# A change to a kernel

A Trainium2 kernel in Tile. Each change is traced through the code before it is run; then its result is given, and at the end why.

## The inputs

From the reference program:

~~~python
D_MODEL = 1024
BATCH = 1
SEQ = 512
DEPTH = 2
MLA_HEADS = 4
MLA_Q_LORA = 384
MLA_KV_LORA = 256
MLA_NOPE_DIM = 128
MLA_ROPE_DIM = 64
MLA_V_DIM = 128
MLA_WIDTH = MLA_HEADS * MLA_V_DIM
ROPE_THETA = 10000.0
Q_BLOCK = 128
MLSTM_HEADS = 4
MLSTM_HEAD_DIM = 64
MLSTM_WIDTH = MLSTM_HEADS * MLSTM_HEAD_DIM
MLSTM_CONV = 5
MLSTM_CHUNK = 64
FNET_GROUPS = 4
FNET_GROUP_DIM = 64
FNET_WIDTH = FNET_GROUPS * FNET_GROUP_DIM
MIX_WIDTH = MLA_WIDTH + MLSTM_WIDTH + FNET_WIDTH
IN_SPLITS = (MLA_Q_LORA, MLA_KV_LORA, MLA_ROPE_DIM, MLSTM_WIDTH, MLSTM_WIDTH, MLSTM_WIDTH, 4 * MLSTM_HEADS, FNET_WIDTH)
D_IN = MLA_Q_LORA + MLA_KV_LORA + MLA_ROPE_DIM + 3 * MLSTM_WIDTH + 4 * MLSTM_HEADS + FNET_WIDTH
D_FF = 2816
PLE_DIM = 256
EPS = 1e-6
kernel_name = 'hybrid_mla_mlstm_fnet_macaron_encoder'
~~~

The reference program's inputs, by name, type and shape:

~~~text
x: float32 [1, 512, 1024]
p: float32 [2, 1, 512, 256]
positions: int32 [1, 512]
ffn1_norm: float32 [2, 1024]
ffn1_w_gate: float32 [2, 1024, 2816]
ffn1_w_up: float32 [2, 1024, 2816]
ffn1_w_down: float32 [2, 2816, 1024]
mix_norm: float32 [2, 1024]
w_in: float32 [2, 1024, 1744]
mla_q_norm: float32 [2, 384]
mla_w_uq: float32 [2, 384, 768]
mla_kv_norm: float32 [2, 256]
mla_w_ukv: float32 [2, 256, 1024]
mlstm_conv_w: float32 [2, 5, 256]
mlstm_conv_b: float32 [2, 256]
mlstm_w_q: float32 [2, 4, 64, 64]
mlstm_w_k: float32 [2, 4, 64, 64]
mlstm_i_bias: float32 [2, 2, 4]
mlstm_f_bias: float32 [2, 2, 4]
mlstm_head_norm: float32 [2, 256]
mlstm_skip: float32 [2, 256]
fnet_w: float32 [2, 4, 64, 64]
fnet_b: float32 [2, 256]
w_out: float32 [2, 1024, 1024]
ffn2_norm: float32 [2, 1024]
ffn2_w_gate: float32 [2, 1024, 2816]
ffn2_w_up: float32 [2, 1024, 2816]
ffn2_w_down: float32 [2, 2816, 1024]
ple_gate_norm: float32 [2, 1024]
ple_w_gate: float32 [2, 1024, 1024]
ple_w_proj: float32 [2, 256, 1024]
ple_post_norm: float32 [2, 1024]
final_norm: float32 [1024]
~~~

## The kernel

This version passes the check below. Parts that the changes do not touch are left out, as marked.

~~~python
import math
from contextlib import ExitStack
import numpy as np
import concourse.bass as bass
import concourse.tile as tile
from concourse import mybir
from concourse._compat import with_exitstack
F32 = mybir.dt.float32
F32R = mybir.dt.float32r
I32 = mybir.dt.int32
AF = mybir.ActivationFunctionType
ALU = mybir.AluOpType
AX = mybir.AxisListType
P = 128
L = 2
D = 1024
T = 512
NT = T // P
NK = D // P
DFF = 2816
NF = DFF // P
QL = 384
KVL = 256
NH = 4
PLE = 256
EPS = 1e-6
HALF = T // 2
LEAD = 5
H = T // 2
PLAIN = 3
PLAIN0 = 4
GROUPS = (5, 4, 4, 4, 5)
NA = max(GROUPS) + 1
QD = 6
NB = HALF + 2
CHUNK = 8 * P
MLA_SCALE = (128 + 64) ** -0.5
_G = {}
_off = 0
for _n, _w in (("ffn1", 8), ("mix", 8), ("ffn2", 8), ("pleg", 8), ("post", 8), ("qn", 3), ("kvn", 2),
               ("cw", 10), ("cb", 2), ("hn", 2), ("skip", 2), ("fb", 2), ("ifb", 16)):
    _G[_n] = (_off, _w)
    _off += _w
GW = _off
NG = L * GW + 8
C_ID = 0
C_ID2 = C_ID + P
C_DFT = C_ID2 + 64
C_INV = C_DFT + 2 * P
C_SGN = C_INV + 1
C_N = C_SGN + 1
TWO_PI = 2.0 * math.pi
_c1 = math.floor(TWO_PI * 2 ** 9) / 2 ** 9
_c2 = math.floor((TWO_PI - _c1) * 2 ** 21) / 2 ** 21
_c3 = TWO_PI - _c1 - _c2
CH = {}
_n = 0
def _chunks(name, count):
    global _n
    CH[name] = _n
    _n += count
_chunks("slab", 4)
_chunks("f1gu", 2 * NF)
_chunks("f1d", NF)
_chunks("inN", 3)
_chunks("inT", 10)
_chunks("inF", 2)
_chunks("small", 1)
_chunks("ukvv", 1)
_chunks("uqr", 2)
_chunks("ukq", NH)
_chunks("out", 8)
_chunks("f2gu", 2 * NF)
_chunks("f2d", NF)
_chunks("proj", 2)
_chunks("gate", 8)
NCH = _n
@with_exitstack
def trunk(ctx: ExitStack, tc, xT, pT, pos, W, gains, cst, dftc, out):
    nc = tc.nc
    pools = lambda name, bufs, **kw: ctx.enter_context(tc.tile_pool(name=name, bufs=bufs, **kw))
    cp = pools("cp", 1)
    hp = pools("hp", 1)
    xp = pools("xp", 1)
    wp = pools("wp", 3)
    sp = pools("sp", 2)
    ps = pools("ps", 4, space=bass.MemoryType.PSUM)
    def bank(tag="ps"):
        return ps.tile([P, T], F32, tag=tag, name=tag)
    mm = nc.tensor.matmul
    V, S, G = nc.vector, nc.scalar, nc.gpsimd
    gv = cp.tile([P, NG], F32, name="gv")
    nc.scalar.dma_start(gv, gains)
    cs = cp.tile([P, C_N], F32, name="cs")
    nc.gpsimd.dma_start(cs, cst)
    ident = cs[:, C_ID:C_ID + P]
    ones = cp.tile([P, 1], F32, name="ones")
    V.memset(ones, 1.0)
    ident2 = cp.tile([P, 64], F32R, name="ident2")
    def late_constants():
        S.copy(ident2, cs[:, C_ID2:C_ID2 + 64])
    def gcol(l, name, i=0):
        o, _ = _G[name]
        c = l * GW + o + i
        return gv[:, c:c + 1]
    def lo_of(lo, x, hi):
        V.tensor_tensor(lo, x, hi.bitcast(F32), op=ALU.subtract)
    def split(hi, lo, x):
        S.copy(hi, x)
        lo_of(lo, x, hi)
    def stream(l, c, width=CHUNK):
        raw = wp.tile([P, width], F32, tag="wraw", name="wraw", bufs=2)
        nc.sync.dma_start(raw, W[l, c, :, 0:width])
        hi = wp.tile([P, width], F32R, tag="whi", name="whi")
        lo = wp.tile([P, width], F32R, tag="wlo", name="wlo")
        split(hi, lo, raw)
        return hi, lo
    def mm3(o, wh, wl, xh, xl, first, last):
        mm(o, wh, xh, start=first, stop=False)
        mm(o, wh, xl, start=False, stop=False)
        mm(o, wl, xh, start=False, stop=last)
    def rsqrt(y, v, n):
        s = sp.tile([P, n], I32, tag="rs_i", name="rs_i")
        V.tensor_single_scalar(s, v.bitcast(I32), 1, op=ALU.arith_shift_right)
        g = sp.tile([P, n], I32, tag="rs_g", name="rs_g")
        V.tensor_scalar(g, s, -1.0, 1597463007.0, op0=ALU.mult, op1=ALU.add)
        g = g.bitcast(F32)
        for i in range(3):
            a = sp.tile([P, n], F32, tag="rs_a", name="rs_a")
            V.scalar_tensor_tensor(a, g, -0.5, g, op0=ALU.mult, op1=ALU.mult)
            V.tensor_tensor(a, a, v, op=ALU.mult)
            t = y if i == 2 else sp.tile([P, n], F32, tag="rs_y", name="rs_y")
            V.scalar_tensor_tensor(t, a, 1.5, g, op0=ALU.add, op1=ALU.mult)
            g = t
    class Norm:
        def __init__(self, n):
            self.n, self.acc, self.sqs = n, None, []
        def square(self, x):
            if self.acc is None:
                self.acc = sp.tile([P, T], F32, tag="sqacc", name="sqacc")
                S.activation(self.acc, x, AF.Square)
                self.sqs.append(None)
            else:
                sq = sp.tile([P, T], F32, tag="sq", name="sq", bufs=1)
                S.activation(sq, x, AF.Square)
                self.sqs.append(sq)
        def sum(self):
            sq = self.sqs.pop(0)
            if sq is not None:
                V.tensor_tensor(self.acc, self.acc, sq, op=ALU.add)
        def add(self, x):
            self.square(x)
            self.sum()
        def tok(self, by=None, pt=None):
            pt = bank("pm") if pt is None else pt
            for c in range(NT):
                mm(pt[:, c:c + 1], self.acc[:, c * P:(c + 1) * P], ones, start=True, stop=True)
            var = sp.tile([P, NT], F32, tag="var", name="var")
            r = sp.tile([P, NT], F32, tag="rtok", name="rtok", bufs=4)
            if by is None:
                V.tensor_scalar(var, pt[:, 0:NT], 1.0 / self.n, EPS, op0=ALU.mult, op1=ALU.add)
            else:
# ... lines 163 to 165 left out
            rsqrt(r, var, NT)
            if by is not None:
                V.tensor_tensor(r, r, by, op=ALU.mult)
            return r
        def bc(self, r, scale=1.0, pb=None):
            pb = bank("pm") if pb is None else pb
            for c in range(NT):
                nc.tensor.transpose(pb[:, c * P:(c + 1) * P], r[:, c:c + 1].to_broadcast([P, P]), ident)
            rb = sp.tile([P, T], F32, tag="rbc", name="rbc", bufs=3)
            S.activation(rb, pb, AF.Copy, scale=scale)
            return rb
    cosT = cp.tile([P, T], F32, name="cosT")
    sinT = cp.tile([P, T], F32, name="sinT")
    def rope_tables():
        def tile(tag, dt=F32, bufs=None):
            return sp.tile([P, T], dt, tag=tag, name="rope", bufs=bufs)
        pi = tile("sq", I32, 1)
        nc.scalar.dma_start(pi, pos)
        r = tile("rbc", bufs=3)
        V.tensor_copy(r, pi)
        V.tensor_scalar(r, r, cs[:, C_INV:C_INV + 1], None, op0=ALU.mult)
        k = tile("rbc", bufs=3)
        V.tensor_scalar(k, r, 1.0 / TWO_PI, None, op0=ALU.mult)
        big = 1.5 * 2.0 ** 23
        V.tensor_scalar(k, k, big, None, op0=ALU.add)
        V.tensor_scalar(k, k, -big, None, op0=ALU.add)
        k1 = tile("sqacc")
        big1 = 1.5 * 2.0 ** 34
        V.tensor_scalar(k1, k, big1, None, op0=ALU.add)
        V.tensor_scalar(k1, k1, -big1, None, op0=ALU.add)
        k0 = tile("sqacc")
        V.tensor_tensor(k0, k, k1, op=ALU.subtract)
        for m, cc in ((k1, _c1), (k0, _c1), (k1, _c2), (k0, _c2), (k, _c3)):
            V.scalar_tensor_tensor(r, m, -cc, r, op0=ALU.mult, op1=ALU.add)
        V.tensor_scalar(r, r, math.pi, -math.pi, op0=ALU.min, op1=ALU.max)
        yield
        sn = tile("sq", bufs=1)
        S.activation(sn, r, AF.Sin)
        S.activation(r, r, AF.Sin, scale=0.5)
        yield
        V.tensor_scalar(sinT, sn, cs[:, C_SGN:C_SGN + 1], None, op0=ALU.mult)
        V.tensor_tensor(r, r, r, op=ALU.mult)
        V.tensor_scalar(cosT, r, -2.0, 1.0, op0=ALU.mult, op1=ALU.add)
        yield
    h = hp.tile([P, NK, T], F32, name="h")
    class Stage:
        def __init__(self, g):
            self.g, self.norm = g, Norm(D)
            self.hi, self.lo = [None] * NK, [None] * NK
        def chunk(self, m, norm=True):
            self.high(m, norm)
            self.low(m, norm)
        def high(self, m, norm=True):
            xh = xp.tile([P, T], F32R, tag="xh", name="xh", bufs=NK)
            S.activation(xh, h[:, m], AF.Copy, scale=self.g(m))
            self.hi[m] = xh
            if norm:
                self.norm.square(h[:, m])
        def low(self, m, norm=True):
            xl = xp.tile([P, T], F32R, tag="xl", name="xl", bufs=NK)
            V.scalar_tensor_tensor(xl, h[:, m], self.g(m), self.hi[m].bitcast(F32), op0=ALU.mult, op1=ALU.subtract)
            self.lo[m] = xl
            if norm:
                self.norm.sum()
        def tok(self):
            self.rt = self.norm.tok()
        def bc(self):
            self.rb = self.norm.bc(self.rt)
    def blocks(o, hi, lo, st, base=0, ks=range(NK)):
        for k in ks:
            b = slice((base + k) * P, (base + k + 1) * P)
            mm3(o, hi[:, b], lo[:, b], st.hi[k], st.lo[k], k == 0, k == NK - 1)
    def ffn(l, cgu, cd, st, nxt, first=False, late=False):
        with tc.tile_pool(name="ap", bufs=1) as ap, tc.manual_schedule():
            items, clock = [], [0.0]
            def item(us, run, tasks=()):
                items.append((clock[0], run, tasks))
                clock[0] += us
            def tile(tag, bufs, shape, dt=F32):
                return ap.tile([P] + shape, dt, tag=tag, name=tag, bufs=bufs)
            def qd(name="qd", dt=F32):
                return tile("qd", QD, [T], dt)
            def qa():
                return tile("qa", 4, [T])
            def pw():
                return tile("pw", 6, [2, T], F32R)
            LAST = NF - GROUPS[-1]
            acts = {}
            def act(f):
                if f not in acts:
                    acts[f] = tile("ah", NA, [T], F32R), tile("al", NA, [T], F32R)
                return acts[f]
            class Chunk:
                def __init__(self, c):
                    self.c, self.raw, self.hi, self.lo = c, None, None, None
                def load(self):
                    if self.raw is None:
                        self.raw = wp.tile([P, CHUNK], F32, tag="wraw", name="wraw", bufs=2)
                        nc.sync.dma_start(self.raw, W[l, self.c])
                def high(self, n=1):
                    if self.hi is None:
                        self.load()
                        self.hi = wp.tile([P, CHUNK], F32R, tag="whi", name="whi")
                        for i in range(n):
                            b = slice(i * CHUNK // n, (i + 1) * CHUNK // n)
                            S.copy(self.hi[:, b], self.raw[:, b])
                def low(self):
                    if self.lo is None:
                        self.high()
                        self.lo = wp.tile([P, CHUNK], F32R, tag="wlo", name="wlo")
                        lo_of(self.lo, self.raw, self.hi)
                def tasks(self, n=1, lead=12.0):
                    def prep():
                        self.high(n)
                        self.low()
                    return [(lead + 6.0, self.load), (lead, prep)]
            np0 = PLAIN0 if first else PLAIN
            Th, Tl = [], []
            xgs, ts, side = {}, {}, []
            def step():
                for x in list(side):
                    if next(x, None) is None:
                        side.remove(x)
            def gated(f):
                ps2 = pairs[f]
                t = qa()
                V.tensor_tensor(t, ps2[0], st.rb, op=ALU.mult)
                S.activation(t, t, AF.Silu)
                yield True
                V.tensor_tensor(t, ps2[1], t, op=ALU.mult)
                ah, al = act(f)
                S.copy(ah, t)
                yield True
                lo_of(al, t, ah)
            def quarters(i):
                xg = xgs[i] = tile("pw", 6, [2, T])
                for j in range(2):
                    S.activation(xg[:, j], h[:, i + 4 * j], AF.Copy, scale=st.g(i + 4 * j))
                t = ts[i] = tile("pw", 6, [4, H])
                b11, b12, b22 = xg[:, 0, 0:H], xg[:, 0, H:T], xg[:, 1, H:T]
                G.tensor_tensor(t[:, 0], b11, b12, op=ALU.subtract)
                G.tensor_tensor(t[:, 1], b22, b12, op=ALU.subtract)
            def combined(i):
                xg, t = xgs.pop(i), ts[i]
                V.scalar_tensor_tensor(t[:, 2], t[:, 0], -1.0, xg[:, 1, H:T], op0=ALU.mult, op1=ALU.subtract)
                V.scalar_tensor_tensor(t[:, 3], t[:, 2], -1.0, xg[:, 1, 0:H], op0=ALU.mult, op1=ALU.subtract)
            def combined_high(i):
                Th.append(tile("th", 4, [4, H], F32R))
                S.copy(Th[i], ts[i])
            def combined_low(i):
                Tl.append(tile("tl", 4, [4, H], F32R))
                lo_of(Tl[i], ts.pop(i), Th[i])
            def gate(f):
                side.append(gated(f))
                next(side[-1])
            pairs = []
            chunks = [Chunk(cgu + n) for n in range(2 * np0)]
            norm_bank = []
            def tok():
                norm_bank.append(bank("pm"))
                st.rt = st.norm.tok(pt=norm_bank[0])
            def bc():
                st.rb = st.norm.bc(st.rt, pb=norm_bank[0])
            def plain(n, ks=range(NK)):
                if n % 2 == 0 and 0 in ks:
                    pairs.append((bank("ps"), bank("pm")))
                blocks(pairs[n // 2][n % 2], chunks[n].hi, chunks[n].lo, st, ks=ks)
            def beside(n):
                if n + 2 < 2 * np0:
                    chunks[n + 2].high()
                if n + 1 < 2 * np0:
                    chunks[n + 1].low()
            def slabs():
                pairs.extend([(bank("ps"), bank("pm")) for _ in range(2)])
                raws, his, los = [], [], []
                half = lambda x, k: x[k // 2][:, k % 2 * T:(k % 2 + 1) * T]
                def load(k):
                    if k % 2 == 0:
                        raws.append(wp.tile([P, CHUNK], F32, tag="wraw", name="wraw", bufs=2))
                    nc.sync.dma_start(half(raws, k), W[l, CH["slab"] + k // 2, :, k % 2 * T:(k % 2 + 1) * T])
                for m in range(3):
                    nc.scalar.dma_start(h[:, m], xT[:, m])
                for k in range(4):
                    load(k)
                    if k:
                        nc.sync.dma_start(h[:, k + 2], xT[:, k + 2])
                for m in range(6, NK):
                    nc.sync.dma_start(h[:, m], xT[:, m])
                for k in range(NK):
                    if k in (2, 4):
                        load(k + 2)
                        load(k + 3)
                    if k % 2 == 0:
                        his.append(wp.tile([P, CHUNK], F32R, tag="whi", name="whi"))
                        los.append(wp.tile([P, CHUNK], F32R, tag="wlo", name="wlo"))
                    st.high(k, norm=False)
                    S.copy(half(his, k), half(raws, k))
                    st.low(k, norm=False)
                    lo_of(half(los, k), half(raws, k), half(his, k))
                    st.norm.square(h[:, k])
                    st.norm.sum()
                    if k >= 6:
                        combined_high(k - 6)
                    if k >= 4:
                        quarters(k - 4)
                    if k >= 6:
                        combined_low(k - 6)
                    if k >= 5:
                        combined(k - 5)
                    for i in range(4):
                        b = slice(i * P, (i + 1) * P)
                        mm3(pairs[i // 2][i % 2], half(his, k)[:, b], half(los, k)[:, b], st.hi[k], st.lo[k],
                            k == 0, k == NK - 1)
                    if k == 6:
                        chunks[4].high()
                chunks[4].low()
                chunks[5].high()
                tok()
            def opening(n):
                def run():
                    plain(n)
                    beside(n)
                    if n == 4:
                        combined(3)
                    if n < 6:
                        combined_high(n - 2)
                    step()
                    for f in {5: (0, 1), 6: (2,), 7: (3,)}.get(n, ()):
                        gate(f)
                    if n < 6:
                        combined_low(n - 2)
                    if n == 4:
                        bc()
                return run
            def opening2():
                for ks in (range(NK - 1), range(NK - 1, NK)):
                    plain(0, ks)
                    plain(1, ks)
                chunks[2].high()
                chunks[2].low()
                quarters(0)
                quarters(1)
                for i in range(2):
                    combined(i)
                    combined_high(i)
                for i in range(2):
                    combined_low(i)
                tok()
                chunks[3].high()
            def later(n):
                def run():
                    plain(n)
                    beside(n)
                    if n == 2:
                        quarters(2)
                        quarters(3)
                    if n in (2, 3):
                        combined(n)
                        combined_high(n)
                    step()
                    if late and n == 5:
                        step()
                    for f in (range(n - 3, n - 2), {4: (0, 1), 5: (2,)}.get(n, ()))[late]:
                        if f >= 0:
                            gate(f)
                    if n in (2, 3):
                        combined_low(n)
                    if n == 2 + late:
                        bc()
                return run
            loads = lambda n: [(18.0, chunks[n].load)]
            if first:
                item(22.4, slabs)
                for n in range(4, 2 * np0):
                    item(5.6, opening(n), loads(n))
            else:
                def prepare():
                    for n in range(2):
                        chunks[n].high()
                        chunks[n].low()
                item(11.2, opening2, [(19.0, lambda: (chunks[0].load(), chunks[1].load())), (18.0, prepare)])
                for n in range(2, 2 * np0):
                    item(5.6, later(n), loads(n))
            U = {}
            def parts(u, src):
                p = U[u]["w", src] = pw()
                S.copy(p[:, 0], U[u][src])
                lo_of(p[:, 1], U[u][src], p[:, 0])
            def load(u, name, half, add=None):
                up = W[l, cgu + 2 * u + 1]
                gate = W[l, cgu + 2 * u]
                def dma():
                    U[u][name] = qd()
                    nc.sync.dma_start(U[u][name], up[:, half * T:(half + 1) * T])
                def acc():
                    nc.gpsimd.dma_start(U[u][name], up[:, T:2 * T] if add == "A22" else gate[:, 0:T],
                                        accum_op=ALU.add)
                return [(24.0, dma), (17.0, acc)] if add else [(17.0, dma)]
            def sums(u):
                d = U[u]
                raw = d["gate"].raw
                d["S2"] = qa()
                V.tensor_tensor(d["S2"], raw[:, 0:T], d["S1"], op=ALU.add)
                d["S4"] = qa()
                V.tensor_tensor(d["S4"], raw[:, T:2 * T], d["S2"], op=ALU.add)
            def right(name):
                if name in ("B11", "B21", "B22"):
                    k0, c = {"B11": (0, 0), "B21": (4, 0), "B22": (4, H)}[name]
                    return [(st.hi[k0 + i][:, c:c + H], st.lo[k0 + i][:, c:c + H]) for i in range(4)]
                j = ("T1", "T3", "T2", "T4").index(name)
                return [(Th[i][:, j], Tl[i][:, j]) for i in range(4)]
            def product(u, o, wh, wl, name, first):
                for i, (bh, bl) in enumerate(right(name)):
                    b = slice(i * P, (i + 1) * P)
                    for j, (x, y) in enumerate(((wh, bh), (wh, bl), (wl, bh))):
                        mm(U[u][o], x[:, b], y, start=first and i + j == 0, stop=i == 3 and j == 2,
                           skip_group_check=not first)
            def small(tag):
                return tile(tag, 2, [H])
            h1, h2 = slice(0, H), slice(H, T)
            def finish(u):
                d = U[u]
                S.activation(d["g2"], d["g2"], AF.Silu)
                G.tensor_tensor(d["g2"], d["g2"], d["c22"], op=ALU.mult)
            def finish2(u):
                d = U.pop(u)
                ah, al = act(u)
                split(ah[:, h2], al[:, h2], d["g2"])
            def p1(u):
                U[u] = {"gate": Chunk(cgu + 2 * u)}
                def run():
                    d = U[u]
                    d["B"] = bank("ps")[:, 0:H]
                    hi, lo = d["gate"].hi, d["gate"].lo
                    product(u, "B", hi[:, 0:T], lo[:, 0:T], "B11", True)
                    d["g1"] = small("g1")
                    S.copy(d["g1"], d["B"])
                    step()
                return run, U[u]["gate"].tasks(2, 10.1)
            def p5(u):
                def run():
                    d = U[u]
                    d["E"] = bank("ps")[:, 0:H]
                    p = d["w", "S1"]
                    product(u, "E", p[:, 0], p[:, 1], "T1", True)
                    step()
                def prep():
                    parts(u, "S1")
                    sums(u)
                return run, load(u, "S1", 0, "A22") + [(7.0, prep)]
            def p2(u, after=None):
                def run():
                    d = U[u]
                    d["A"] = bank("pm")[:, 0:H]
                    hi, lo = d["gate"].hi, d["gate"].lo
                    product(u, "A", hi[:, T:2 * T], lo[:, T:2 * T], "B21", True)
                    V.tensor_tensor(d["g1"], d["g1"], d["A"], op=ALU.add)
                    G.tensor_tensor(d["g1"], d["g1"], st.rb[:, h1], op=ALU.mult)
                    step()
                    if after is not None:
                        finish2(after)
                return run, []
            def p6(u):
                def run():
                    d = U[u]
                    p = d["w", "S2"]
                    product(u, "B", p[:, 0], p[:, 1], "T2", False)
                    d["g2"] = small("g2")
                    S.copy(d["g2"], d["B"])
                return run, [(7.0, lambda: parts(u, "S2"))]
            def p7(u, after=None):
                def run():
                    d = U[u]
                    p = d["w", "S3"]
                    product(u, "B", p[:, 0], p[:, 1], "T3", False)
                    d["c22"] = small("c22")
                    S.copy(d["c22"], d["B"])
                    V.scalar_tensor_tensor(d["c22"], d["E"], -1.0, d["c22"], op0=ALU.mult, op1=ALU.subtract)
                    S.activation(d["g1"], d["g1"], AF.Silu)
                    if u >= LAST:
                        G.tensor_tensor(d["g1"], d["g1"], st.rb[:, h1], op=ALU.mult)
                        G.tensor_tensor(d["c22"], d["c22"], st.rb[:, h2], op=ALU.mult)
                    if after is not None:
                        finish(after)
                return run, load(u, "S3", 0, "A11") + [(7.0, lambda: parts(u, "S3"))]
            def p4(u):
                def run():
                    d = U[u]
                    p = d["w", "A22"]
                    product(u, "B", p[:, 0], p[:, 1], "T4", False)
                    V.scalar_tensor_tensor(d["g1"], d["B"], -1.0, d["g1"], op0=ALU.mult, op1=ALU.mult)
                    ah, al = act(u)
                    split(ah[:, h1], al[:, h1], d["g1"])
                return run, load(u, "A22", 1) + [(7.0, lambda: parts(u, "A22"))]
            def p3(u):
                def run():
                    d = U[u]
                    p = d["w", "S4"]
                    product(u, "E", p[:, 0], p[:, 1], "B22", False)
                    V.tensor_tensor(d["g2"], d["g2"], d["E"], op=ALU.add)
                    G.tensor_tensor(d["g2"], d["g2"], st.rb[:, h2], op=ALU.mult)
                return run, [(7.0, lambda: parts(u, "S4"))]
            pys = {}
            def flush(m, last):
                y = pys.pop(m)
                if not last:
                    py, y = y, qa()
                    V.tensor_tensor(y, py, st.rb, op=ALU.mult)
                V.scalar_tensor_tensor(h[:, m], y, 0.5, h[:, m], op0=ALU.mult, op1=ALU.add)
                if last:
                    nxt.high(m)
                    if m:
                        nxt.low(m - 1)
                    if m == NK - 1:
                        nxt.low(m)
            def down(f0, nf, pieces, last):
                ws = {}
                for m, a, b in pieces:
                    tasks, new = [], []
                    for j in range((m * nf + a) // 8, (m * nf + b - 1) // 8 + 1):
                        if j not in ws:
                            ws[j] = Chunk(cd + f0 + j)
                            tasks += ws[j].tasks(lead=8.0)
                    def run(m=m, a=a, b=b):
                        if a == 0:
                            pys[m] = bank("pm" if m % 2 or last and m < 4 else "ps")
                        for i in range(a, b):
                            w = ws[(m * nf + i) // 8]
                            c = slice((m * nf + i) % 8 * P, ((m * nf + i) % 8 + 1) * P)
                            mm3(pys[m], w.hi[:, c], w.lo[:, c], *acts[f0 + i], i == 0, i == nf - 1)
                        if b == nf:
                            flush(m, last)
                    yield 0.7 * (b - a), run, tasks
            def put(us, rt):
                item(us, *rt)
            SL = 1.434
            put(SL, p1(np0))
            put(SL, p5(np0))
            put(SL, p2(np0))
            g, f0 = 0, 0
            for u in range(np0, NF - 1):
                prev = u - 1 if u > np0 else None
                put(SL, p6(u))
                put(SL, p1(u + 1))
                put(SL, p7(u, prev))
                put(SL, p5(u + 1))
                put(SL, p4(u))
                put(SL, p2(u + 1, prev))
                put(SL, p3(u))
                if u == f0 + GROUPS[g]:
                    rope = rope_tables() if first and g == 0 else None
                    for m, x in enumerate(down(f0, GROUPS[g], [(m, 0, GROUPS[g]) for m in range(NK)], False)):
                        item(*x)
                        if rope and m in (0, 4, 6):
                            if m == 0:
                                item(0.0, late_constants)
                            item(0.0, lambda rope=rope: next(rope))
                    f0 += GROUPS[g]
                    g += 1
            u, n = NF - 1, GROUPS[g]
            order = [(0, 0, 2), (1, 0, 2), (0, 2, n - 1), (1, 2, n - 1), (2, 0, n - 1),
                     (0, n - 1, n), (1, n - 1, n), (2, n - 1, n), (3, 0, n)]
            ds = list(down(f0, n, order + [(m, 0, n) for m in range(4, NK)], True))
            put(SL, p6(u))
            item(*ds[0])
            put(SL, p7(u, u - 1))
# ... lines 632 to 640 left out
            for t0, run, _ in items:
                while tasks and tasks[0][0] <= t0:
                    tasks.pop(0)[2]()
                run()
    def mix(l, st, nxt):
        with tc.tile_pool(name="mp", bufs=1) as mp, tc.manual_schedule(engines={mybir.EngineType.PE}):
            SLOTS = {"t2": 5, "tm": 3, "w1": 6, "sx": 4, "cx": 4, "m": 8, "hs": 2, "lat": 10}
            def t2(name, tag="t2", dt=F32):
                return mp.tile([P, T], dt, tag=tag, name=name, bufs=SLOTS[tag])
            def pair(name, tag):
                return t2(name + "h", tag, F32R), t2(name + "l", tag, F32R)
            def xpair():
                return (xp.tile([P, T], F32R, tag="xh", name="xh", bufs=NK),
                        xp.tile([P, T], F32R, tag="xl", name="xl", bufs=NK))
            def inT(i, tag="ps"):
                wh, wl = stream(l, CH["inT"] + i)
                pt = bank(tag)
                blocks(pt, wh, wl, st)
                return pt
            ys = [None] * NK
            def tokens(first, n, width, after=()):
                per = -(-NK // n)
                pns = [bank() for _ in range(NT)]
                for k in range(NK):
                    if k % per == 0:
                        wh, wl = stream(l, first + k // per, width * min(per, NK - k))
                    b = slice((k % per) * width, (k % per + 1) * width)
                    for c in range(NT):
# ... lines 669 to 676 left out
            va = mp.tile([P, NT, NH, 65], F32, name="va")
            V.memset(va[:, :, :, 64:65], 1.0)
            g16 = mp.tile([P, NT, 16], F32, name="g16")
# ... lines 680 to 691 left out
            na = mp.tile([P, NT, 8], F32, name="na")
# ... lines 693 to 695 left out
            gp = mp.tile([P, NT, 2, 2, 32], F32, name="gp")
# ... lines 697 to 701 left out
            def row(name):
                return t2(name, "w1")[0:64]
# ... lines 704 to 719 left out
            mprev = mp.tile([64, NT], F32, name="mprev")
# ... lines 721 to 725 left out
            blm = mp.tile([64, NT], F32, name="blm")
            V.tensor_tensor(blm[0:32], b3[0:32, :, P - 1], m3[0:32, :, P - 1], op=ALU.subtract)
            V.tensor_tensor(blm[32:64], b3[32:64, :, 0], m3[32:64, :, 0], op=ALU.subtract)
            dec = mp.tile([64, NT], F32, name="dec")
            V.tensor_tensor(dec, blm, mprev, op=ALU.add)
            S.activation(dec, dec, AF.Exp)
            rhl = mp.tile([P, T], F32R, name="rhl")
# ... lines 733 to 741 left out
            def latent_in(pt, nm, fs, tag):
                f = t2("lat", tag)
                S.copy(f, pt)
                nm.add(pt)
                fs.append(f)
            def latent_out(fs, rb, gname):
                out = []
                for j, f in enumerate(fs):
                    V.scalar_tensor_tensor(f, f, gcol(l, gname, j), rb, op0=ALU.mult, op1=ALU.mult)
                    out.append(pair("lat", "lat"))
                    split(*out[j], f)
                return out
            def halves_swapped(src):
                rot = t2("rot")
                for q in range(4):
                    nc.scalar.dma_start(rot[32 * q:32 * q + 32], src[32 * (q ^ 1):32 * (q ^ 1) + 32])
                return rot
            def rope(src, rot):
                V.tensor_tensor(src, src, cosT, op=ALU.mult)
                V.tensor_tensor(rot, rot, sinT, op=ALU.mult)
                V.tensor_tensor(src, src, rot, op=ALU.add)
# ... lines 763 to 767 left out
            for n, z in ((1, qa), (2, qb)):
# ... lines 769 to 773 left out
                for a in range(n):
                    dst = mp.tile([P, NT, 2, 4], F32, name="col%d%d" % (n, a))
# ... lines 776 to 781 left out
            colN = mp.tile([P, NT, 2, 4], F32, name="colN")
# ... lines 783 to 789 left out
            decN = mp.tile([P, 4, NT], F32, name="decN")
# ... lines 791 to 852 left out
            warm = sp.tile([P, 1], F32, tag="mxs", name="warm", bufs=4)
            S.activation(warm, xc[1][:, 0:1], AF.Exp, scale=0.0)
            def gate_out(j):
                pt = inT(2 + j)
                s = t2("sg", "sx")
                V.tensor_tensor(s, pt, st.rb, op=ALU.mult)
                sg.append(s)
            Cst = [mp.tile([P, NT, 2, 65], F32, name="cst%d" % j) for j in range(2)]
            blk = mp.tile([P, 6, 2, 65], F32, name="blk")
            tis = mp.tile([P, 6, 2, 65], F32, name="tis")
            G.memset(blk, 0.0)
            def states(d, j):
# ... lines 865 to 869 left out
                for i, c in enumerate(order):
                    for e in range(2):
                        mm(pu[64 * e:64 * e + 64, 65 * i:65 * i + 65], kw[:, c, e], va[:, c, 2 * j + e],
                           start=True, stop=True)
                step = 1 if d == 0 else -1
                for i, c in enumerate(order):
                    u = pu[:, 65 * i:65 * i + 65]
                    if i == 0:
                        V.tensor_copy(Cst[j][:, c + step, d], u)
                    else:
                        V.scalar_tensor_tensor(Cst[j][:, c + step, d], Cst[j][:, c, d],
                                               decN[:, 2 * d + j, c:c + 1], u, op0=ALU.mult, op1=ALU.add)
            pSs, Es, hNs, hs = {}, {}, {}, []
# ... lines 883 to 895 left out
            def similar(hd):
                j, e = hd // 2, hd % 2
                er = slice(64 * e, 64 * e + 64)
                pS = pSs[hd] = bank("pm")
                for c in range(NT):
                    ts = slice(c * P, (c + 1) * P)
                    mm(pS[:, ts], kT[j][er, ts], qT[j][er, ts], start=True, stop=True)
            def decay(hd, d):
                pr = bank("ps")
                mm(pr, ident2[:, 32 * d + hd:32 * d + hd + 1].to_broadcast([P, P]), rhl, start=True, stop=True)
                E = t2("E", "tm")
# ... lines 907 to 915 left out
            def outputs(hd, d):
                j, e = hd // 2, hd % 2
                if d == 0:
                    hNs[hd] = mp.tile([P, 2, NT, 65], F32, tag="hN", name="hN", bufs=2)
# ... lines 920 to 931 left out
                den = sp.tile([P, 2, NT], F32, tag="den", name="den")
# ... lines 933 to 942 left out
            def spectral_weights():
                dh, dl = [], []
                for i in range(2):
                    raw = wp.tile([P, NT * NB], F32, tag="wraw", name="wraw", bufs=2)
                    nc.sync.dma_start(raw, dftc[i])
                    a = wp.tile([P, NT * NB], F32R, tag="whi", name="whi")
                    b = wp.tile([P, NT * NB], F32R, tag="wlo", name="wlo")
# ... lines 950 to 962 left out
            def over_time(j, i):
                pu = bank()
                for c in range(NT):
                    b = slice(c * NB, (c + 1) * NB)
                    zb = slice((c % 2) * 256 + j * P, (c % 2) * 256 + (j + 1) * P)
                    zh, zl = zs[c // 2]
                    mm3(pu[:, 0:NB], zh[:, zb], zl[:, zb], dh[i][:, b], dl[i][:, b], c == 0, c == NT - 1)
                uh, ul = pair("u", "t2" if i + j == 2 else "cx")
                split(uh[:, 0:NB], ul[:, 0:NB], pu[:, 0:NB])
                us[j, i] = uh, ul
            def over_features(j, i):
                mb = slice((2 * j + i) * P, (2 * j + i + 1) * P)
                uh, ul = us[j, i]
                pe = E2[j, i] = bank()
                mm3(pe[:, 0:NB], mhl[0][:, mb], mhl[1][:, mb], uh[:, 0:NB], ul[:, 0:NB], True, True)
            def mirrored(j):
                even, odd = E2[j, 0], E2[j, 1]
                os = t2("os")
                S.copy(os[:, 0:NB], odd[:, 0:NB])
                y = t2("yf")
                fb = gcol(l, "fb", j)
                V.scalar_tensor_tensor(y[:, 0:HALF + 1], even[:, 0:HALF + 1], fb, os[:, 0:HALF + 1],
                                       op0=ALU.add, op1=ALU.subtract)
                V.scalar_tensor_tensor(y[:, T - 1:HALF:-1], even[:, 1:HALF], fb, os[:, 1:HALF],
                                       op0=ALU.add, op1=ALU.add)
                ys[6 + j] = pair("y", "cx")
                split(*ys[6 + j], y)
            def head_norm():
                ssq = sp.tile([P, 4 * NT], F32, tag="ssq", name="ssq")
# ... lines 992 to 997 left out
                rr = sp.tile([P, 4 * NT], F32, tag="rr", name="rr")
# ... lines 999 to 1003 left out
            def gated_out(j):
                pt = bank("pm")
                for c in range(NT):
                    nc.tensor.transpose(pt[:, c * P:(c + 1) * P], hs[j][:, c * P:(c + 1) * P], ident)
                y = t2("ym", "tm")
                V.scalar_tensor_tensor(y, pt, gcol(l, "hn", j), xc[j], op0=ALU.mult, op1=ALU.add)
                V.tensor_tensor(y, y, sg[j], op=ALU.mult)
                ys[4 + j] = pair("y", "sx")
                split(*ys[4 + j], y)
            def up(wh, wl, base, src):
                pt = bank()
                for j in range(len(src)):
                    b = slice((base + j) * P, (base + j + 1) * P)
                    mm3(pt, wh[:, b], wl[:, b], src[j][0], src[j][1], j == 0, j == len(src) - 1)
                return pt
            kqs, qr, vs, probs, turned, pys = [], [], [], {}, {}, {}
            def ups(hd, w=None):
                wh, wl = w or stream(l, CH["ukq"] + hd, 640)
                k, q = xpair(), xpair()
                split(*k, up(wh, wl, 0, ck))
                split(*q, up(wh, wl, 2, cq))
                kqs.append((k, q))
            def rotary(i):
                wh, wl = stream(l, CH["uqr"] + i, 384)
                pt = up(wh, wl, 0, cq)
                f = t2("f")
                S.copy(f, pt)
                return f, halves_swapped(f)
            def rotated(f, rot):
                rope(f, rot)
                for e in range(2):
                    q = t2("qr", "w1", F32R)
                    src = f[64 * e:64 * e + 64]
                    S.copy(q[0:64], src)
                    lo_of(q[64:128], src, q[0:64])
                    qr.append(q)
            def value(c):
                pt = bank()
                ts = slice(c * P, (c + 1) * P)
                for j in range(2):
                    b = slice(j * T, (j + 1) * T)
                    mm3(pt, ck[j][0][:, ts], ck[j][1][:, ts], vw[0][:, b], vw[1][:, b], j == 0, j == 1)
                v = xpair()
                split(*v, pt)
                vs.append(v)
            def score(hd, c):
# ... lines 1050 to 1055 left out
                mx = sp.tile([P, 1], F32, tag="mxs", name="mxs", bufs=4)
                V.tensor_reduce(mx, pS, axis=AX.X, op=ALU.max, negate=True)
                pr = t2("prob", "m")
                sm = sp.tile([P, 1], F32, tag="sms", name="sms", bufs=4)
# ... lines 1060 to 1066 left out
            def turn(hd, kt):
                pt = bank()
                for c in range(NT):
                    nc.tensor.transpose(pt[:, c * P:(c + 1) * P], probs[hd, c][:, kt * P:(kt + 1) * P], ident)
                turned[hd, kt] = pair("p", "t2")
                split(*turned[hd, kt], pt)
            def apply(hd, kt):
                if kt == 0:
                    pys[hd] = bank()
                b = slice(hd * P, (hd + 1) * P)
                mm3(pys[hd], vs[kt][0][:, b], vs[kt][1][:, b], *turned[hd, kt], kt == 0, kt == NT - 1)
                if kt == NT - 1:
                    ys[hd] = pair("y", ("hs", "tm", "lat", "lat")[hd])
                    split(*ys[hd], pys[hd])
            def output(m, ks, po=None):
                if po is None:
                    po = bank("pm" if m % 2 else "ps")
                    wos[m] = stream(l, CH["out"] + m)
                wh, wl = wos[m]
                for k in ks:
                    b = slice(k * P, (k + 1) * P)
                    mm3(po, wh[:, b], wl[:, b], ys[k][0], ys[k][1], k == 6, k == 3)
                if k == 3:
                    V.tensor_tensor(h[:, m], h[:, m], po, op=ALU.add)
                    nxt.chunk(m)
                return po
# ... lines 1093 to 1150 left out
            for i, (hd, c) in enumerate(pairs):
# ... lines 1152 to 1162 left out
                if i in (1, 5):
                    ups(2 + i // 4)
                if hd == 3 and c in (0, 2):
                    po = output(0, (6, 7, 4, 5) if c == 0 else (0, 1, 2), po)
            apply(*pairs[-1])
# ... lines 1168 to 1172 left out
    def ple(l, st, nxt):
        with tc.tile_pool(name="pp", bufs=2) as pp, tc.manual_schedule(engines={mybir.EngineType.PE}):
            raw = wp.tile([P, 2 * T], F32, tag="wraw", name="wraw", bufs=2)
            nc.sync.dma_start(raw, pT[l])
            ph = wp.tile([P, 2 * T], F32R, tag="whi", name="whi")
            pl = wp.tile([P, 2 * T], F32R, tag="wlo", name="wlo")
# ... lines 1179 to 1182 left out
            for m in range(NK):
# ... lines 1184 to 1189 left out
                e = pp.tile([P, T], F32, tag="e", name="e", bufs=NK)
# ... lines 1191 to 1193 left out
            def gate(i, pg, ts):
                t = pp.tile([P, T], F32, tag="t", name="t")[:, ts]
                V.tensor_tensor(t, pg, st.rb[:, ts], op=ALU.mult)
                S.activation(t, t, AF.Sigmoid)
                V.tensor_tensor(t, t, es[i][:, ts], op=ALU.mult)
                V.tensor_tensor(h[:, i, ts], h[:, i, ts], t, op=ALU.add)
            def post(r, pb=None):
                rb = nm.bc(r, pb=pb)
                for i in range(NK):
                    V.scalar_tensor_tensor(es[i], es[i], gcol(l, "post", i), rb, op0=ALU.mult, op1=ALU.mult)
            if nxt is not None:
                pgs = []
                for m in range(NK):
                    gh, gl = stream(l, CH["gate"] + m)
                    pgs.append(bank("pm" if m % 2 else "ps"))
                    blocks(pgs[m], gh, gl, st)
# ... lines 1210 to 1215 left out
                    for i in ((), (), (0, 1, 2), (m,))[min(m, 3)]:
                        gate(i, pgs[i], slice(0, T))
                        nxt(i)
                return
            def fg(m):
                return gv[:, L * GW + m:L * GW + m + 1]
# ... lines 1222 to 1224 left out
            def final_tok(b):
                pt = bank("pm")
                for c in range(NT // 2):
                    cs2 = slice(c * P, (c + 1) * P)
                    mm(pt[:, c:c + 1], accs[b][:, cs2], ones, start=True, stop=False)
                    for i, sq in enumerate(sqs[b]):
                        mm(pt[:, c:c + 1], sq[:, cs2], ones, start=False, stop=i == 1)
                var = sp.tile([P, NT], F32, tag="var", name="var")[:, 0:NT // 2]
                V.tensor_scalar(var, pt[:, 0:NT // 2], 1.0 / D, EPS, op0=ALU.mult, op1=ALU.add)
                r = sp.tile([P, NT], F32, tag="rtok", name="rtok", bufs=4)
                rsqrt(r[:, 0:NT // 2], var, NT // 2)
                rs.append(r)
            def final_out(b):
                pb = bank("pm")
                for c in range(NT // 2):
                    nc.tensor.transpose(pb[:, c * P:(c + 1) * P], rs[b][:, c:c + 1].to_broadcast([P, P]), ident)
                pb = pb[:, 0:T // 2]
                for i, (m, n) in enumerate(((0, 4), (4, 7), (7, 8))):
                    x = h[:, m:n, half[b]]
                    if n < NK:
                        V.tensor_tensor(x, x, pb.unsqueeze(1).to_broadcast([P, n - m, T // 2]), op=ALU.mult)
                    else:
                        V.scalar_tensor_tensor(x[:, 0], x[:, 0], fg(m), pb, op0=ALU.mult, op1=ALU.mult)
                    (nc.scalar if i % 2 else nc.sync).dma_start(out[:, m:n, half[b]], x)
            for b in range(2):
                pgs = []
                acc = pp.tile([P, T // 2], F32, tag="acc", name="acc")
                accs.append(acc)
                for m in range(NK):
                    if b == 0:
                        raw = pp.tile([P, CHUNK], F32, tag="gr", name="gr", bufs=3)
                        nc.sync.dma_start(raw, W[l, CH["gate"] + m])
                        gw.append((pp.tile([P, CHUNK], F32R, tag="gh", name="gh", bufs=NK),
                                   pp.tile([P, CHUNK], F32R, tag="gl", name="gl", bufs=NK)))
                        split(*gw[m], raw)
                    pgs.append(bank("pm" if m % 2 else "ps")[:, 0:T // 2])
                    for k in range(NK):
                        kb = slice(k * P, (k + 1) * P)
                        mm3(pgs[m], gw[m][0][:, kb], gw[m][1][:, kb], st.hi[k][:, half[b]], st.lo[k][:, half[b]],
                            k == 0, k == NK - 1)
                    if b == 0 and m in (0, 3):
                        norm_banks.append(bank("pm"))
                    if b == 0 and m == 0:
                        st.rt = st.norm.tok(pt=norm_banks[0])
                    if b == 0 and m == 3:
                        st.rb = st.norm.bc(st.rt, pb=norm_banks[0])
                        r = nm.tok(pt=norm_banks[1])
                    if b == 0 and m == 5:
                        post(r, norm_banks[1])
                    if b == 1 and m == 4:
                        final_tok(0)
                    if b == 1 and m == 6:
                        final_out(0)
                    for i in (range(6) if m == 5 else range(max(6, m), m + 1)) if b == 0 else (m,):
                        gate(i, pgs[i], half[b])
                        sq = acc if i == 0 else pp.tile([P, T // 2], F32, tag="sq", name="sq")
                        S.activation(sq, h[:, i, half[b]], AF.Square)
# ... lines 1282 to 1289 left out
    def stage(l, name):
        return Stage(lambda m: gcol(l, name, m))
    warm = bank("pm")
    S.copy(sp.tile([P, 1], F32, tag="mxs", name="table", bufs=4), ones)
# ... lines 1294 to 1296 left out
    for l in range(L):
# ... lines 1298 to 1301 left out
        st = stage(l + 1, "ffn1") if l + 1 < L else None
        ple(l, s_pl, st and st.chunk)
def _lhs(w):
    k, m = w.shape
    return w.reshape(k // P, P, m // P, P).transpose(2, 1, 0, 3).reshape(m // P, P, k)
def _rhs(w):
    k, n = w.shape
    return w.reshape(k // P, P, n).transpose(1, 0, 2).reshape(P, -1)
def _cols(v):
    return v.reshape(-1, P).T
def _pack(a):
    W = np.zeros((L, NCH, P, CHUNK), np.float32)
    gains = np.zeros((P, NG), np.float32)
    for l in range(L):
        def put(name, i, blk):
            W[l, CH[name] + i, :, :blk.shape[1]] = blk
# ... lines 1318 to 1340 left out
        tiles = _lhs(np.concatenate([mx, mo, ckv, kr, kr, cq], 1))
# ... lines 1342 to 1368 left out
        for m in range(NK):
            put("gate", m, t[m])
        for n, v in (("ffn1", a["ffn1_norm"][l]), ("mix", a["mix_norm"][l]), ("ffn2", a["ffn2_norm"][l]),
                     ("pleg", a["ple_gate_norm"][l]), ("post", a["ple_post_norm"][l]), ("qn", a["mla_q_norm"][l]),
# ... lines 1373 to 1382 left out
def _constants():
    cst = np.zeros((P, C_N), np.float64)
    cst[:, C_ID:C_ID + P] = np.eye(P)
    cst[:, C_ID2:C_ID2 + 64] = np.tile(np.eye(64), (2, 1))
# ... lines 1387 to 1399 left out
def kernel(**inputs):
# ... lines 1401 to 1414 left out
    args = [nc.dram_tensor(f"in_{n}", v.shape, mybir.dt.from_np(v.dtype), kind="ExternalInput").ap()
            for n, v in arrays.items()]
    args.append(nc.dram_tensor("out_0", (P, NK, T), F32, kind="ExternalOutput").ap())
# ... lines 1418 to 1423 left out
~~~

## The check

Each version is built for the chip and then run in the instruction-level simulator with its race detector on. The run must end, and the outputs must be finite and agree with the reference within bounds. A version can fail by a data race, a semaphore race, a deadlock, NaN or inf, wrong values, a read of memory that it has not written, or a refusal by the build. The simulator fills memory that was never written with NaN and refuses most reads of bytes that still belong to an earlier tile. Tile gives a tile its slot at its first write; tiles of one tag take their slots in the order in which the code first writes them, while other ready work may be reordered; a deadlock over slots is found when the kernel is built. The race detector takes semaphore waits and drains, with what follows from them, as order. Queue order serves between TensorE's matmuls and transposes, except in the row-tile case below; on another engine it does not order a compute instruction's write after an earlier compute instruction's read, whatever the distance. It also counts as data races, when nothing orders them, two engines on one PSUM bank and 32-partition quadrant, reads included; two matmuls from different row tiles of one tiling mode into one bank and quadrant; and two Pool instructions in which different Q7 cores both read or both write the same 16 partitions, the cores being counted from each operand's start partition. A wait on an engine's compute instruction covers its earlier compute instructions. Most reads of SBUF or PSUM bytes last written under another tensor's name are refused, padding included.

## Change 1, to the kernel above

~~~diff
--- before.py
+++ after.py
@@ -27,8 +27,8 @@
 HALF = T // 2
 LEAD = 5
 H = T // 2
-PLAIN = 3
-PLAIN0 = 4
+PLAIN = 2
+PLAIN0 = 3
 GROUPS = (5, 4, 4, 4, 5)
 NA = max(GROUPS) + 1
 QD = 6
@@ -318,6 +318,13 @@
             def gate(f):
                 side.append(gated(f))
                 next(side[-1])
+            S1, S2, S3 = 100, 101, 102
+            plan = ({5: (0, 1), S1: (None, None, 2), S2: (None,), S3: (None,)} if first else
+                    {S1: (0, 1), S2: (None,), S3: (None,)} if late else
+                    {3: (None, 0), S1: (None, 1), S2: (None,), S3: (None,)})
+            def gating(n):
+                for f in plan.get(n, ()):
+                    step() if f is None else gate(f)
             pairs = []
             chunks = [Chunk(cgu + n) for n in range(2 * np0)]
             norm_bank = []
@@ -389,9 +396,7 @@
                         combined(3)
                     if n < 6:
                         combined_high(n - 2)
-                    step()
-                    for f in {5: (0, 1), 6: (2,), 7: (3,)}.get(n, ()):
-                        gate(f)
+                    gating(n)
                     if n < 6:
                         combined_low(n - 2)
                     if n == 4:
@@ -422,12 +427,7 @@
                     if n in (2, 3):
                         combined(n)
                         combined_high(n)
-                    step()
-                    if late and n == 5:
-                        step()
-                    for f in (range(n - 3, n - 2), {4: (0, 1), 5: (2,)}.get(n, ()))[late]:
-                        if f >= 0:
-                            gate(f)
+                    gating(n)
                     if n in (2, 3):
                         combined_low(n)
                     if n == 2 + late:
@@ -500,7 +500,8 @@
                     product(u, "B", hi[:, 0:T], lo[:, 0:T], "B11", True)
                     d["g1"] = small("g1")
                     S.copy(d["g1"], d["B"])
-                    step()
+                    if u == np0:
+                        gating(S1)
                 return run, U[u]["gate"].tasks(2, 10.1)
             def p5(u):
                 def run():
@@ -508,7 +509,8 @@
                     d["E"] = bank("ps")[:, 0:H]
                     p = d["w", "S1"]
                     product(u, "E", p[:, 0], p[:, 1], "T1", True)
-                    step()
+                    if u == np0:
+                        gating(S2)
                 def prep():
                     parts(u, "S1")
                     sums(u)
@@ -521,7 +523,8 @@
                     product(u, "A", hi[:, T:2 * T], lo[:, T:2 * T], "B21", True)
                     V.tensor_tensor(d["g1"], d["g1"], d["A"], op=ALU.add)
                     G.tensor_tensor(d["g1"], d["g1"], st.rb[:, h1], op=ALU.mult)
-                    step()
+                    if u == np0:
+                        gating(S3)
                     if after is not None:
                         finish2(after)
                 return run, []
~~~

### Trace

1. The diff, hunk by hunk.
 - `PLAIN` 3→2, `PLAIN0` 4→3: `np0` becomes 3 (first) or 2, so `chunks` has 6 or 4 entries and the seven-product units start one earlier.
 - `plan`/`gating`: new schedule for `gate` and `step`, which touch tag `qa` (4 slots), `ah`/`al` and the PSUM pairs.
 - `opening`: gates 0, 1 at n=5.
 - `later`: gating by `plan`, the late variant gating nothing here.
 - `p1`, `p5`, `p2`: unconditional `step()` becomes `gating(S1/S2/S3)` for `u == np0` only.

2. Indices, first variant. `slabs` uses `chunks[4]` and `chunks[5]`, both below 6. Opening n=4 makes `pairs[2]` and runs `combined(3)`, `combined_high(2)`, `combined_low(2)`, `bc()`. n=5 runs `combined_high(3)`, gates 0 and 1, `combined_low(3)`. All four `Th`/`Tl` exist before p5(3) multiplies by "T1". In the others, `opening2` touches `chunks[0..3]`, and `later(2)`, `later(3)` finish quarters 2 and 3. No index leaves its list.

3. Is the stored weight layout the same for a plain f and a product f? `_pack` is partly left out. From printed lines, p1 takes `hi[:, 0:T]` against B11 (k=0..3) and p2 `hi[:, T:2 * T]` against B21 (k=4..7), the same k-blocks that `blocks` walks. Signs: T1 is stored as b11-b12, T2 as T1-b22 in the usual naming. The four products then leave minus the up result, which p4 and p7 undo with `-1.0`. So a plain up chunk serves, and f=2 and f=3 can change roles on what is printed.

4. Do all gates finish now that later `step()` calls are gone? First: S1 steps gates 0 and 1 twice (ends them) and opens 2; S2 and S3 end 2. Not late: n=3 opens 0; S1 moves 0 and opens 1; S2 ends 0; S3 ends 1. Late: S1 opens 0 and 1, S2 does their second part, S3 their `lo_of`. `side` empties each time, and `acts` are complete before `down` at u=5.

5. PSUM, first: ps goes to pairs 0, 1, 2 and B(3); E(3) is the fifth and needs pair 0, read by gate 0 at n=5. pm goes to pairs 0, 1, norm, pair 2; A(3) is the fifth, and pair 0's second bank was read in S1. Others: ps holds pairs 0, 1, B(2), E(2); pm holds pair 0, norm, pair 1, A(2). B(3) comes after gate 0. These close.

6. Item clocks, not first: opening2 0, later(2) 11.2, later(3) 16.8, p1(2) 22.4, p5(2) 23.834, p2(2) 25.268, p6(2) 26.702, p1(3) 28.136, p7(2) 29.57, p5(3) 31.004. The executor drains `tasks[0][0] <= t0` and only then calls `run()`. The building of `tasks` (lines 632 to 640) is left out; popping the head up to t0 implies time order.

7. `wraw` (2 slots) there: c0, c1, c2, c3, gate 2, gate 3, gate 4. Gate 2 (load 6.3, drained at 11.2) reuses c2, whose `low` is in opening2. Gate 3 (12.036, drained at 16.8) reuses c3, lowered by `beside(2)`. Gate 4 (22.074, drained at 22.4) follows `sums(2)` at 16.834. `whi`: gate 2 takes c1's slot after `plain(1)`, gate 3 takes c2's after `plain(2)`. These close.

8. `pw` (6 slots): in `later(2)` the seventh and eighth tiles reuse xg0 and xg1, both finished in opening2. S1(2) parts come at 16.834, drained at 22.4 after `combined_low(3)`. This closes.

9. `qa` (4 slots), first variant. p1(3) is at 33.6, p5(3) 35.034, p2(3) 36.468. Gates 0, 1 take two at 28.0; S2(3), S4(3) take two at 33.6; gate 2 takes the slot of S2(3). Live then are t of gate 2 and S4(3); S2(3) was split at 30.902 and gates 0, 1 are done. Two slots are free for `sums(4)`. It fits.

10. `qa`, not first and not late. Gate 0 at 16.8, S2(2), S4(2) at 22.4, gate 1 in S1. p5(3)'s prep is at 31.004 - 7 = 24.004, drained at 25.268. Gate 0 ended in S2 and `parts(2, "S2")` ran at 19.702, drained at 22.4. Live: gate 1 and S4(2); two free. It fits.

11. `qa`, late. Does the same prep still find two slots? Before p1(2) runs, `sums(2)` takes slots 1 and 2 for S2(2), S4(2), and `parts(2, "S2")` ends S2(2). In p1(2), S1 is `(0, 1)`: two `t = qa()` take slots 3 and 4. In p5(2), S2 does `V.tensor_tensor(t, ps2[1], t, ...)` and `S.copy(ah, t)`. The last read, `lo_of(al, t, ah)`, waits for S3, inside p2(2)'s `run`.
 Prep 24.004 is above p5(2)'s 23.834 and at most p2(2)'s 25.268, so it drains before that `run`. It calls `sums(3)`: `d["S2"] = qa()` gets the one free slot, S2(2)'s. `d["S4"] = qa()` finds S4(2) live until `parts(2, "S4")` (35.306 - 7 = 28.306, drained at 29.57) and both t tiles live until S3.

12. Can the blocked write be overtaken? S4(3) is written by `V.tensor_tensor`. The releases need `lo_of`, also a `V` instruction, issued later in p2(2) or at 29.57. S2(3) cannot free itself: it feeds S4(3), and its `parts` come later. `ffn` opens `tc.manual_schedule()` without an engine list, whereas `mix` and `ple` name only the PE, so Vector order here is the written order. The Vector queue is strict FIFO, as the Trainium skill says of VectorE. The write waits on instructions behind it: a cycle.

13. Did the earlier version have this? Late gates 0 and 1 opened at n=4 and ended by two steps at n=5, so before p2(3) only gate 2 and S3's predecessors lived: gate 2 ended in p5(3), before the 35.204 prep drained at 36.468. Two slots were free. The new order holds one more gate across that prep.

14. Weighing. Indices, PSUM, weight tags and the other two variants close. The late variant needs five `qa` tiles from four slots, with every release behind the blocked Vector write. The call passing `late` lies in left-out lines, but both versions carry dedicated branches for it. Forecast: a deadlock over slots, found at the build.

Verdict before the run: it deadlocks (chance of passing: 7 in 100).

### Result

The version deadlocked.

~~~text
DeadlockException: Deadlock detected!
Tile qa_11148 (needed by I-11149, InstTensorTensor from kernel.py::470) is waiting for a slot of tag 'qa' (without tag= or offset=, a tile's tag is its name) of pool 'ap' (bufs=4); all of that tag's slots are held by qa_11083, qa_11112, qa_11115, qa_11146.
Tile wraw_11246 (needed by I-11247, InstDMACopy from kernel.py::264) is waiting for a slot of tag 'wraw' (without tag= or offset=, a tile's tag is its name) of pool 'wp' (bufs=2); all of that tag's slots are held by wraw_11029, wraw_11095.
If the tiles on a line above must be live at the same time, raise bufs= for their tag or give some of them another tag.
  line 1421, in kernel: with _tile.TileContext(nc) as tc:
~~~

## Trying a fix

Step 11 found this: `qa_11148` is S4(3), and its holders are S4(2) `qa_11083`, the two gate tiles `qa_11112` and `qa_11115`, and S2(3) `qa_11146`. `wraw_11246` waits behind it. Both late gates must end in p5(2), before `sums(3)` is issued.

~~~diff
--- before.py
+++ after.py
@@ -321,5 +321,5 @@
             S1, S2, S3 = 100, 101, 102
             plan = ({5: (0, 1), S1: (None, None, 2), S2: (None,), S3: (None,)} if first else
-                    {S1: (0, 1), S2: (None,), S3: (None,)} if late else
+                    {S1: (0, 1, None), S2: (None,)} if late else
                     {3: (None, 0), S1: (None, 1), S2: (None,), S3: (None,)})
             def gating(n):
~~~

Gates 0 and 1 still open in p1(2) once `st.rb` exists. The added step there and the one in p5(2) end both, so only S4(2) holds a `qa` slot when `sums(3)` needs two. The peak stays four, and the PSUM pairs are read no later than before. The risk left is in unprinted lines: packing for the chunks whose role changed, and the task order; both look unlikely to fail. Chance of passing: 80 in 100.

The patched version passed the check.

The run confirms that the patched order builds and passes; it was not run on a chip. The patch cures the fault, keeps both shorter openings and gives up spreading the two late gates over p1, p5 and p2. "Both late gates must end in p5(2)" is false: with S4(2), one open gate leaves two slots, so `S1: (0, None)`, `S2: (None, 1)`, `S3: (None, None)` would also fit by the count of slots; that order was not run. "The peak stays four" is false for the late variant: S4(2) and the two gates make three live tiles in p1(2), and S4(2), S2(3) and S4(3) make three at the prep.

## Why change 1 failed

The rule is in the check statement: a tile gets its slot at its first write, tiles of one tag in written order, and a deadlock over slots is found at the build. The four slots are the code's `tile("qa", 4, [T])`. Before the change, the late variant had three plain pairs, and two steps at `n` = 5 ended gates 0 and 1 before the first `sums` of the seven-product units.

On a chip. The build stops while the instructions are being ordered, so no program exists and nothing reaches a chip.

The trace in hindsight. Steps 11 and 12 decided it. The drain order they use was inferred in step 6, because the `tasks` lines are left out.

Step 13 is false in its count: "only gate 2 and S3's predecessors lived" and "Two slots were free". At the 35.204 prep of the earlier late variant, gate 2 had ended in `p5(3)` and S2(3) had been split. Only S4(3) lived, so three slots were free; S3 is in tag `qd`. Its "holds one more gate across that prep" should be two gates, 0 and 1. The conclusion stands. The patched version ends both before its own prep, the one at 24.004, without a third plain pair.

To carry over. When work that holds or frees tiles of a shared tag moves under `tc.manual_schedule()`, list which tiles of the shared tag are live when each timed prep is drained, for every variant, and check whether any release stands behind the write that needs a slot.
